# A change to a kernel

A Trainium2 kernel in raw Bass. Each change is traced through the code before it is run; then its result is given, and at the end why.

## The inputs

From the reference program:

~~~python
D_MODEL = 2048
BATCH = 1
SEQ = 256
DEPTH = 1
GRID_W = 64
CTX_LEN = 256
HEAD_DIM = 128
N_Q_HEADS = 16
N_KV_HEADS = 4
Q_PER_KV = N_Q_HEADS // N_KV_HEADS
ATTN_WIDTH = N_Q_HEADS * HEAD_DIM
KV_WIDTH = N_KV_HEADS * HEAD_DIM
N_FOURIER_GROUPS = 4
FOURIER_GROUP_DIM = 256
FOURIER_WIDTH = N_FOURIER_GROUPS * FOURIER_GROUP_DIM
N_BRANCHES = 2
Q_END = ATTN_WIDTH
K_END = Q_END + KV_WIDTH
V_END = K_END + KV_WIDTH
F_END = V_END + FOURIER_WIDTH
IN_WIDTH = F_END + N_BRANCHES * D_MODEL
D_FF = 4 * D_MODEL
N_MOD = 6
Q_BLOCK = 128
ROPE_THETA = 10000.0
ROPE_AXIS_PAIRS = HEAD_DIM // 4
EPS = 1e-6
kernel_name = 'hybrid_gqa_fnet_adaln_prefix_block'
_drawn_inputs = setup_inputs
def setup_inputs(seed: int = 0) -> dict:
    key = jax.random.key(seed)
    ks = jax.random.split(key, 17)
    def nrm(k, shape, scale):
        return jax.random.normal(k, shape, dtype=jnp.float32) * scale
    return {
        'x': nrm(ks[0], (BATCH, SEQ, D_MODEL), 1.0),
        'c': nrm(ks[1], (BATCH, D_MODEL), 1.0),
        'ctx': nrm(ks[2], (BATCH, CTX_LEN, D_MODEL), 1.0),
        'c_ctx': nrm(ks[3], (D_MODEL,), 1.0),
        'w_ada': nrm(ks[4], (DEPTH, D_MODEL, N_MOD * D_MODEL), 0.5 * D_MODEL ** -0.5),
        'b_ada': nrm(ks[5], (DEPTH, N_MOD * D_MODEL), 0.02),
        'norm1_g': 1.0 + nrm(ks[6], (DEPTH, D_MODEL), 0.02),
        'w_in': nrm(ks[7], (DEPTH, D_MODEL, IN_WIDTH), D_MODEL ** -0.5),
        'q_norm_g': 1.0 + nrm(ks[8], (DEPTH, HEAD_DIM), 0.02),
        'k_norm_g': 1.0 + nrm(ks[9], (DEPTH, HEAD_DIM), 0.02),
        'w_attn_o': nrm(ks[10], (DEPTH, ATTN_WIDTH, D_MODEL), ATTN_WIDTH ** -0.5),
        'w_fourier': nrm(ks[11], (DEPTH, FOURIER_WIDTH, D_MODEL), FOURIER_WIDTH ** -0.5),
        'w_out': nrm(ks[12], (DEPTH, D_MODEL, D_MODEL), D_MODEL ** -0.5),
        'norm2_g': 1.0 + nrm(ks[13], (DEPTH, D_MODEL), 0.02),
        'w1': nrm(ks[14], (DEPTH, D_MODEL, D_FF), D_MODEL ** -0.5),
        'w2': nrm(ks[15], (DEPTH, D_FF, D_MODEL), D_FF ** -0.5),
        'final_norm_g': 1.0 + nrm(ks[16], (D_MODEL,), 0.02),
    }
def setup_inputs(seed=0):
    import zlib
    import numpy as np
    out = dict(_drawn_inputs(seed))
    spreads = {}
    factors = {'ctx': 6.324,
     'norm1_g': 8.0,
     'q_norm_g': 8.0,
     'k_norm_g': 8.0,
     'norm2_g': 5.904,
     'final_norm_g': 2.914}
    for name, (base, spread) in spreads.items():
        noise = np.random.default_rng([zlib.crc32(name.encode()), seed]).standard_normal(out[name].shape)
        drawn = base * np.exp(spread * noise) if base else spread * noise
        out[name] = jnp.asarray(drawn.astype(out[name].dtype))
    for name, factor in factors.items():
        out[name] = (out[name] * factor).astype(out[name].dtype)
    return out
~~~

## The kernel

This version passes the check below. Parts that the changes do not touch are left out, as marked.

~~~python
from contextlib import ExitStack
import numpy as np
import concourse.bass as bass
from concourse import mybir
F32 = mybir.dt.float32
F32R = mybir.dt.float32r
ALU = mybir.AluOpType
ACT = mybir.ActivationFunctionType
AX = mybir.AxisListType
P = 128
D = 2048
T = 256
TB = T // P
KT = D // P
HD = 128
NH = 16
NKV = 4
QPK = NH // NKV
DFF = 4 * D
FW = 1024
FG = 256
NE = FG // 2 + 1
NO = FG // 2 - 1
NC = 1024
HC = 512
EPS = 1e-6
SCALE = HD ** -0.5
K0, V0, FO0, GA0, GF0 = 2048, 2560, 3072, 4096, 6144
RAW = 8
SPL = 4
AHEAD = 2
AHEAD_MODS = 2
GROUPS = 4
QUARTERS = 4
KV = [kind + str(q) for q in range(QUARTERS) for kind in "KV"]
CHUNKS = [(name, 2) for name in KV]
CHUNKS += [("F", 16), ("Q0", 16), ("Q1", 16), ("GA0", 16), ("GA1", 16),
          ("GF0", 16), ("GF1", 16), ("A0", 16), ("B0", 8), ("A1", 16), ("B1", 8), ("O0", 16), ("O1", 16)]
CI = {name: i for i, (name, _) in enumerate(CHUNKS)}
MODS = [kind + str(q) for q in range(QUARTERS) for kind in "SC"]
TWO_BLOCKS = KV + MODS
MOD_BANK = {"S": 4, "C": 7}
KV_BEHIND = [20, 24, 28, 34, 36, 40, 44, 50, 52, 56, 64, 64, 64, 64, 64, 64]
KV_TILES = [(name, n) for name in KV for n in range(2)]
# ... lines 45 to 51 left out
MODS_END = 1 + max(m for m, (name, _) in enumerate(TILES) if name in MODS)
for _name, _n in CHUNKS[len(KV):]:
    TILES += [(_name, k) for k in range(_n)]
LAST = {name: m for m, (name, _) in enumerate(TILES)}
FIRST = {name: TILES.index((name, 0)) for name in LAST}
M1 = len(TILES)
N1 = DFF // NC
M2 = M1 + N1 * KT
N2 = DFF // P * (D // NC)
CI1 = len(CHUNKS)
SPLITS = [m for m, (name, _) in enumerate(TILES) if name not in MODS]
NTH = {m: n for n, m in enumerate(SPLITS)}
SLOT_OF = {m: n % SPL for m, n in NTH.items()}
BEFORE = {m: SPLITS[n - SPL] if n >= SPL else None for m, n in NTH.items()}
W1 = len(SPLITS)
KV_AT = SPLITS[:len(KV_TILES)]
SPLIT_AHEAD = 2
SPLIT_AT = {16: [KV_AT[0]], 18: [KV_AT[1]]}
# ... lines 70 to 74 left out
GATE_ENDS = [LAST[name] for name in ("GA0", "GA1", "GF0", "GF1")]
# ... lines 76 to 82 left out
ADA_COLS = [6, 7, 8, 9, 4, 5, 10, 11]
SPLIT_POS = {m: p for p, tiles in SPLIT_AT.items() for m in tiles}
FETCH_AT = {KV_AT[0]: 14.5, KV_AT[1]: 16.5} | {m: SPLIT_POS[m] + 0.5 for m in KV_AT[2:]}
FETCH = sorted(range(M1), key=lambda m: FETCH_AT.get(m, m))
STREAM = []
ADA_AT = {}
ADA_END = {}
def pace(m):
    name, k = TILES[m]
    if m <= MODS_END:
        return 0.0
    if name == "F" or name == "B1" or (name == "GA0" and k < 10):
        return 0.6
    if (name == "Q1" and k < 6) or (name == "O0" and k < 8):
        return 0.8
    return 1.0
PER_UNIT = 128.0 / sum(pace(m) for m in range(M1 - 5))
# ... lines 100 to 112 left out
STREAM_AT = {("M", m): i for i, (kind, m, _) in enumerate(STREAM) if kind == "M"}
def quarter_end(q):
    return LAST[f"C{q}"]
MODULATE = {quarter_end(q) + 2: 2 * q for q in range(QUARTERS)}
MODULATE |= {19: 1} | {FIRST[f"K{q}"]: 2 * q + 1 for q in range(1, QUARTERS)}
KV_OUT = {FIRST[f"V{q}"]: f"K{q}" for q in range(QUARTERS)}
KV_OUT |= {FIRST[f"K{q + 1}" if q + 1 < QUARTERS else "F"]: f"V{q}" for q in range(QUARTERS)}
TAB_LOAD, TAB_K = FIRST["S2"] + 4, FIRST["C2"] + 2
MOD_COLS = {LAST[name] + (3 if name[0] == "S" else 2 if name in ("C1", "C2") else 1): p for p, name in enumerate(MODS)}
MOD_ADD = {LAST[name] + (5 if name[0] == "S" else 2): p for p, name in enumerate(MODS)}
XTR = {2 + n: [("x", n)] for n in range(4)} | {6 + n: [("c", n), ("x", 4 + n)] for n in range(4)}
# ... lines 124 to 126 left out
FOUR_LO = {FIRST["Q0"] + 10 + g: g for g in range(4)}
K_SQUARES = {LAST[f"K{QUARTERS - 1}"] + 1 + t: t for t in range(4)}
K_ROPE = {FIRST["F"] + (0, 2, 5, 8)[t]: t for t in range(4)}
KTR = {FIRST["F"] + 11 + t: t for t in range(4)}
SQ_Q = {FIRST["Q0"] + 16 + g: (0, g) for g in range(4)} | {FIRST["Q1"] + 17 + 2 * g: (1, g) for g in range(4)}
ROPE_Q = {FIRST["Q0"] + 17 + g: (0, g) for g in range(4)} | {FIRST["Q1"] + 19 + 2 * g: (1, g) for g in range(4)}
QTR = {FIRST["Q0"] + 19 + g: (0, g) for g in range(4)} | {FIRST["Q1"] + 21 + 2 * g: (1, g) for g in range(4)}
UNITS = NH * TB
SLOT0 = FIRST["Q1"] + 8
SLOTS = {SLOT0 + 2 * u: u for u in range(UNITS + 3)}
OH = {SLOT0 + 2 * UNITS + 1 + g: g for g in range(4)}
OL = {SLOT0 + 2 * (UNITS + 2) + g: g for g in range(4)}
MTR = {FIRST["B0"] + 10 + g: (0, g) for g in range(4)} | {FIRST["O0"] + 1 + g: (1, g) for g in range(4)}
ROWS_FIRST = (0, 2, 1, 3)
LAST_BANKS = (0, 2, 4, 6, 1, 3, 5, 7)
POOL_ADDS = (1, 3, 5)
SQUARES2 = (0, 1, 2, 3, 4, 6, 5, 7)
XS_NOW = 3
XS_PARTS = [[(0, NC), (NC, D)], [(0, HC), (HC, NC), (NC, D)]]
G1_LOAD, G2_LOAD = FIRST["Q0"] + 24, FIRST["A0"] + 4
X_LOAD = {FIRST["B1"] + 4 + 4 * i: i for i in range(4)}
ADA_SUM = {m + 1: (jc, 0) for m, jc in ADA_END.items() if jc < 6} | {m + 6: (jc, 1) for m, jc in ADA_END.items() if jc in (4, 5)}
GATE2 = [("ada", jc, half) for jc in (6, 7) for half in range(2)]
MISC = [("vec", 0)]
# ... lines 151 to 168 left out
MISC_AT, _uses = {}, {4: 0, 5: 0, 6: 0, 7: 0}
# ... lines 170 to 182 left out
HI = [("f", g) for g in range(4)] + [("o", g) for g in range(4)]
HI += [("m", k) for k in MTR.values()] + [("xs", f) for f in (0, 1, 3, 5, 7, 9, 11, 13, 15)]
HI_AT = {key: i + 1 for i, key in enumerate(HI)}
def block_program(nc, x, c, ctx_, c_ctx, w_ada, b_ada, norm1_g, w_in, q_norm_g, k_norm_g,
                  w_attn_o, w_fourier, w_out, norm2_g, w1, w2, final_norm_g,
                  identity, pairs, dft, rope_c, rope_s, out):
    with ExitStack() as stack:
# ... lines 190 to 197 left out
        def place(name, shape, dt, region, skip=0):
            return nc.alloc_sbuf_tensor_at(name, shape, dt, offset=where[region] + skip)
        def little(name, shape, dt=F32):
            t = nc.alloc_sbuf_tensor_at(name, shape, dt, offset=small[0])
            n = 4
            for d in shape[1:]:
                n *= d
            small[0] += (n + 31) // 32 * 32
            return t
        raw = place("raw", [P, RAW, NC], F32, "raw")
        wh = place("wh", [P, SPL, NC], F32R, "wh")
        wl = place("wl", [P, SPL, NC], F32R, "wl")
# ... lines 210 to 214 left out
        cT = [place(f"cT{i}", [P, KT, T], F32R, "c", i * 16384) for i in range(2)]
        oS = [place("oS0", [P, KT, T], F32R, "q"), place("oS1", [P, KT, T], F32R, "kv")]
        mT = [place(f"mT{i}", [P, KT, T], F32R, "h", i * 16384) for i in range(2)]
        h2T = [place(f"h2T{i}", [P, KT, T], F32R, "h", i * 16384) for i in range(2)]
        yT = [place(f"yT{i}", [P, FW // P, T], F32R, "f", i * 8192) for i in range(2)]
        hidS = [place(f"hidS{i}", [P, 2, 2, T], F32R, "f", 8192 + i * 4096) for i in range(2)]
        xt = place("xt", [P, TB, D], F32, "x")
        ct = place("ct", [P, TB, D], F32, "kv")
# ... lines 223 to 246 left out
        hs = place("hs", [P, TB, NC], F32, "f")
        hmod2 = place("hmod2", [P, 2, 2, T], F32, "f", 8192)
        hid = place("hid", [P, DFF // P, T], F32, "x")
        g1row = place("g1row", [P, D], F32, "g1")
        dft_sb = place("dft_sb", [P, TB, 3 * FG], F32, "g1")
        ropeC = place("ropeC", [P, TB, HD], F32, "g1", TB * 3 * FG * 4)
        ropeS = place("ropeS", [P, TB, HD], F32, "g1", TB * (3 * FG + HD) * 4)
# ... lines 254 to 290 left out
        bank = [stack.enter_context(nc.psum_tensor(f"bank{i}", [P, HC], F32)) for i in range(8)]
        def hi_slot(m):
            return wh[:, SLOT_OF[m], :]
        def lo_slot(m):
            return wl[:, SLOT_OF[m], :]
        def wait_x2(eng, i):
            n = sum(j <= i for j in POOL_ADDS)
            if i in POOL_ADDS:
                eng.wait_ge(x2_pool, n)
            else:
                eng.wait_ge(x2_ready, i + 1 - n)
        def last_part(t_all, b):
            n, half, t = b // 4, b // 2 % 2, b % 2
            return t_all[:, t, n * NC + half * HC:n * NC + (half + 1) * HC]
        def sem(name):
            return stack.enter_context(nc.semaphore(name))
# ... lines 307 to 311 left out
        raw_full = [sem(f"raw_full{i}") for i in range(RAW)]
# ... lines 313 to 332 left out
        wl_done = sem("wl_done")
        gemm_done = sem("gemm_done")
        bank_full = sem("bank_full")
        bank_free = sem("bank_free")
        misc_full = {b: sem(f"misc_full{b}") for b in (5, 6, 7)}
        misc_free = {b: sem(f"misc_free{b}") for b in (5, 6, 7)}
# ... lines 339 to 361 left out
        h2_lo = sem("h2_lo")
        hT_full = sem("hT_full")
        hid_ready = sem("hid_ready")
        hs_hi = sem("hs_hi")
        hs_lo = sem("hs_lo")
        z_full = sem("z_full")
        gz_ready = sem("gz_ready")
# ... lines 369 to 372 left out
        block = stack.enter_context(nc.Block())
        def misc_wait_full(eng, key):
            b, n = MISC_AT[key]
            eng.wait_ge(misc_full[b], n + 1)
            return bank[b]
        def misc_wait_freed(eng, key):
            b, n = MISC_AT[key]
            eng.wait_ge(misc_free[b], n + 1)
        def wait_bank(eng, ci, last, b):
            if b < 3:
                eng.wait_ge(bank_full, 3 * ci + b + 1)
            else:
                eng.wait_ge(gemm_done, last + 1)
        @block.sync
        def _(sp):
            def slot_free(s):
                if s < RAW:
                    return
                kind, a, k = STREAM[s - RAW]
                if kind == "M" and TILES[a][0] in MODS:
                    sp.wait_ge(gemm_done, a + 1)
                elif kind == "M":
                    sp.wait_ge(wl_done, NTH[a] + 1)
                else:
                    sp.wait_ge(mac_step, a * KT + k + 1)
            def tile_source(m):
                name, k = TILES[m]
# ... lines 400 to 413 left out
            for n in range(4):
                t, source = ((xt, x), (ct, ctx_))[n // 2]
                sp.dma_start(t[:, n % 2, :], source[n % 2 * P:(n % 2 + 1) * P, :]).then_inc(tokens_in[n], 16)
            for s, (kind, a, k) in enumerate(STREAM):
                if kind == "M" and a == G1_LOAD:
                    b, n = MISC_AT["four2", 3]
                    sp.wait_ge(misc_full[b], n + 1)
                    sp.dma_start(g1row[:], b_ada[2 * D:3 * D].partition_broadcast(P)).then_inc(g1_in, 16)
                if kind == "M" and a == G2_LOAD:
                    sp.wait_ge(pv_done, UNITS)
                    sp.dma_start(g2row[:], b_ada[5 * D:6 * D].partition_broadcast(P)).then_inc(g2_in, 16)
                if kind == "M" and a in X_LOAD:
                    n, t = divmod(X_LOAD[a], TB)
                    sp.wait_ge(gemm_done, LAST["A1"] + 1)
                    sp.dma_start(x1[:, t, n * NC:(n + 1) * NC], x[t * P:(t + 1) * P, n * NC:(n + 1) * NC]).then_inc(xr_in, 16)
                slot_free(s)
                if kind == "M":
# ... lines 431 to 434 left out
                if kind == "M" and TILES[a][0] in TWO_BLOCKS:
                    dst = dst.rearrange("p (t n) -> p t n", t=2)
                sp.dma_start(dst, src).then_inc(raw_full[s % RAW], 16)
            def load_w1(i, k):
                s = S1 + k
                if isinstance(i, int) and i == 0 and k < RAW:
                    slot_free(s)
                else:
                    sp.wait_ge(wl_done, i * KT + (W1 + k - RAW + 1))
                sp.dma_start(raw[:, s % RAW, :], w1[k * P:(k + 1) * P, bass.ts(i, NC)])\
                    .then_inc(raw_full[s % RAW], 16)
            for k in range(KT):
                load_w1(0, k)
            with nc.sync.Fori(1, N1) as i:
                for k in range(KT):
                    load_w1(i, k)
            with nc.sync.Fori(0, N2 // 8) as g:
                for j in range(8):
                    sp.wait_ge(wl_done, g * 8 + (W2 + j - RAW + 1))
                    sp.dma_start(raw[:, (S1 + j) % RAW, :],
                                 w2[bass.ds(g * 512 + (j // 2) * P, P), (j % 2) * NC:(j % 2 + 1) * NC])\
                        .then_inc(raw_full[(S1 + j) % RAW], 16)
            sp.wait_ge(x1_ready, 8)
            sp.dma_start(fgrow[:], final_norm_g.partition_broadcast(P)).then_inc(fg_in, 16)
            for b in range(TB):
                for half in range(2):
                    part = slice(half * NC, (half + 1) * NC)
                    sp.wait_ge(res_ready, 2 * b + half + 1)
                    sp.dma_start(out[b * P:(b + 1) * P, part], res[:, b, part]).then_inc(stored, 16)
            sp.wait_ge(stored, 16 * 2 * TB)
        @block.gpsimd
        def _(pool):
# ... lines 467 to 471 left out
            def then(ins):
                steps[0] += 1
                ins.then_inc(pool_step, 1)
                pool.wait_ge(pool_step, steps[0])
            def rstd(result, total, mean, width, n):
                then(nc.gpsimd.tensor_scalar(mean, total, 1.0 / width, EPS, ALU.mult, ALU.add))
                return nc.gpsimd.tensor_tensor(result, mean, half_neg[:, 0:n], ALU.pow)
# ... lines 479 to 486 left out
            for ch in range(2):
# ... lines 488 to 490 left out
                then(nc.gpsimd.tensor_scalar(qs[:, ch, :], rsq[:, ch, :], SCALE, None, ALU.mult))
                nc.gpsimd.tensor_scalar(nqs[:, ch, :], qs[:, ch, :], -1.0, None, ALU.mult).then_inc(rstd_ready, 1)
            for parts, result, seen, early, n in ((ss1, rs1, sq1_ready, (5, 7), 4), (ss2, rs2, sq2_ready, (3, 7), 6)):
                for t in range(TB):
# ... lines 495 to 511 left out
        def _(act):
# ... lines 513 to 520 left out
            def token_squares(n):
                t = (xt, ct)[n // 2]
                act.wait_ge(tokens_in[n], 16)
                if n:
                    act.wait_ge(sqx_ready, n)
                nc.scalar.activation(junk_x[:], t[:, n % 2, :], ACT.Square, accum_out=ssx[:, n:n + 1])\
                    .then_inc(sqx_ready, 1)
# ... lines 528 to 536 left out
            def split_hi(slot_wait, s, slot, n_raw):
                act.wait_ge(raw_full[s % RAW], n_raw)
                if slot_wait is not None:
                    act.wait_ge(gemm_done, slot_wait)
                nc.scalar.activation(slot, raw[:, s % RAW, :], ACT.Copy).then_inc(wh_done, 1)
            def modulate_hi(k):
                for vv, dst in enumerate((hT, cT)):
                    n = 2 * k + vv
                    act.wait_ge(h_tmp, 2 * n + 2)
                    nc.scalar.activation(dst[0][:, 2 * k:2 * k + 2, :], hmod[:, vv, :, :], ACT.Copy).then_inc(h_hi, 1)
            def evacuate(name, func, dest, banks=range(4), **kw):
                for b in banks:
                    wait_bank(act, CI[name], LAST[name], b)
                    nc.scalar.activation(dest(b), bank[b][:], func, **kw).then_inc(bank_free, 1)
            def cut(t, col):
                return lambda b: t[:, b % 2, col + b // 2 * HC:col + (b // 2 + 1) * HC]
            def squares(src, junk, total, seen, n):
                for h in range(4):
                    if n + h:
                        act.wait_ge(seen, n + h)
                    nc.scalar.activation(junk(h), src(h), ACT.Square, accum_out=total(h)).then_inc(seen, 1)
            def gate_out(m, banks):
                name, ch = TILES[m][0], int(TILES[m][0][2])
                if name == "GA0":
                    misc_wait_full(act, ("q", (1, 3)))
                evacuate(name, ACT.Tanh, cut(gateA if name[1] == "A" else gateF, ch * NC), banks, scale=0.5)
            def post(m):
# ... lines 564 to 675 left out
                for ch in range(2):
                    if m == LAST[f"O{ch}"]:
                        for i, b in enumerate(ROWS_FIRST if ch else range(4)):
# ... lines 679 to 685 left out
                            for key in {1: GATE2[:1], 2: GATE2[1:2], 3: GATE2[2:]}.get(i, []) if ch else []:
                                _, jc, half = key
                                bank_g = misc_wait_full(act, key)
                                nc.scalar.activation(acc[:, jc % 2, half * HC:(half + 1) * HC], bank_g[:], ACT.Copy)\
                                    .then_inc(misc_free[MISC_AT[key][0]], 1)
            def modulate2_hi(g):
                def high(j0, j1):
                    nc.scalar.activation(h2T[0][:, 2 * g + j0:2 * g + j1, :], hmod2[:, g % 2, j0:j1, :], ACT.Copy)\
                        .then_inc(hi_done, 1)
                if g == 0:
                    act.wait_ge(h2_tmp, 1)
                    high(0, 1)
                misc_wait_freed(act, ("xs", g))
                high(1 if g == 0 else 0, 2)
            for m in range(M1):
# ... lines 701 to 709 left out
                if m in MODULATE:
                    modulate_hi(MODULATE[m])
            def hi_1(i, k):
                s = S1 + k
                split_hi(i * KT + (M1 + k - SPL + 1), s, wh[:, k % SPL, :], i * (16 * KT // RAW) + 16 * (s // RAW + 1))
            def hidden(i, g):
                act.wait_ge(hT_full, i * 4 + (g + 1))
                nc.scalar.activation(hid[:, bass.ds(i * 8 + 2 * g, 2), :], bank[4 + g][:].rearrange("p (f t) -> p f t", f=2),
                                     ACT.Square).then_inc(hid_ready, 1)
            for k in range(KT):
                hi_1(0, k)
                if k < AHEAD:
                    post(M1 - AHEAD + k)
                if k == AHEAD - 1:
                    for g in range(XS_NOW):
                        modulate2_hi(g)
                if XS_NOW <= k < 8:
                    modulate2_hi(k)
            with nc.scalar.Fori(1, N1) as i:
                for k in range(KT):
                    hi_1(i, k)
                    if 3 <= k < 7:
                        hidden(i - 1, k - 3)
            def hi_2(g, j):
                s = S1 + j
                if j % 4 == 0:
                    q = j // 4
                    if not (isinstance(g, int) and g == 0):
                        act.wait_ge(gemm_done, g * 8 + (M2 + j - 4))
                    nc.scalar.activation(hidS[0][:, q, :, :], hid[:, bass.ds(g * 4 + 2 * q, 2), :], ACT.Copy)\
                        .then_inc(hs_hi, 1)
                split_hi(g * 8 + (M2 + j - SPL + 1), s, wh[:, j % SPL, :],
                         g * (16 * 8 // RAW) + 16 * ((s + (M2 - M1)) // RAW + 1))
            for j in range(8):
                hi_2(0, j)
                if j == 1:
                    for g in range(4):
                        hidden(N1 - 1, g)
            with nc.scalar.Fori(1, N2 // 8) as g:
                for j in range(8):
                    hi_2(g, j)
# ... lines 751 to 759 left out
        def _(dve):
            steps = [0]
            def then(ins):
                steps[0] += 1
                ins.then_inc(dve_step, 1)
                dve.wait_ge(dve_step, steps[0])
# ... lines 766 to 780 left out
            def rope_tables(which):
                pair = gq[:, which, :].rearrange("p (j two) -> p j two", two=2)
                for t in range(TB):
                    then(nc.vector.tensor_tensor(tabC[:, t, :], ropeC[:, t, :], gq[:, which, :], ALU.mult))
                    s_in = ropeS[:, t, :].rearrange("p (j two) -> p j two", two=2)
                    s_out = tabS[:, t, :].rearrange("p (j two) -> p j two", two=2)
                    for e in range(2):
                        then(nc.vector.tensor_tensor(s_out[:, :, e], s_in[:, :, e], pair[:, :, 1 - e], ALU.mult))
# ... lines 789 to 823 left out
            def split_lo(n_wh, s, hi, lo):
                dve.wait_ge(wh_done, n_wh)
                nc.vector.tensor_tensor(lo, raw[:, s % RAW, :], hi.bitcast(F32), ALU.subtract)\
                    .then_inc(wl_done, 1)
# ... lines 828 to 843 left out
            def rotate(src, dst, t, n):
                c_b = tabC[:, t, :].unsqueeze(1).to_broadcast([P, n, HD])
                s_b = tabS[:, t, :].rearrange("p (j two) -> p j two", two=2)
                s4 = src.rearrange("p (h j two) -> p h j two", h=n, two=2)
                d4 = dst.rearrange("p (h j two) -> p h j two", h=n, two=2)
                for e in range(2):
                    then(nc.vector.tensor_tensor(d4[:, :, :, e], s4[:, :, :, 1 - e],
                                                 s_b[:, :, e].unsqueeze(1).to_broadcast([P, n, HD // 2]), ALU.mult))
                s3 = src.rearrange("p (h d) -> p h d", h=n)
                then(nc.vector.tensor_tensor(s3, s3, c_b, ALU.mult))
                return nc.vector.tensor_tensor(dst, dst, src, ALU.add)
            def cut(t, col):
                return lambda b: t[:, b % 2, col + b // 2 * HC:col + (b // 2 + 1) * HC]
            def post(m):
# ... lines 858 to 947 left out
                for ch in range(2):
# ... lines 949 to 965 left out
                    if m == LAST[f"O{ch}"]:
                        dve.wait_ge(xr_in, 16 * 4)
                        for i, b in enumerate(ROWS_FIRST if ch else range(4)):
# ... lines 969 to 975 left out
                            part = cut(x1, ch * NC)(b)
                            nc.vector.tensor_tensor(part, part, scr[:, i, :], ALU.add).then_inc(x1_ready, 1)
                if m in MTR:
                    ch, g = MTR[m]
# ... lines 980 to 982 left out
                    nc.vector.scalar_tensor_tensor(mT[1][:, f:f + 2, :].rearrange("p f t -> p (f t)"), b[:], 0.5,
                                                   mT[0][:, f:f + 2, :].rearrange("p f t -> p (f t)").bitcast(F32),
                                                   ALU.mult, ALU.subtract)\
                        .then_inc(misc_free[MISC_AT["m", (ch, g)][0]], 1)
            def modulate2(g):
                b = misc_wait_full(dve, ("xs", g))
                if g >= 2:
                    dve.wait_ge(h2_lo, g)
                for j, done in ((0, h2_tmp), (1, misc_free[MISC_AT["xs", g][0]])):
                    f = 2 * g + j
                    nc.vector.tensor_scalar(hmod2[:, g % 2, j, :], b[:, j * T:(j + 1) * T], gain2[:, f:f + 1],
                                            mods2[:, 0, f:f + 1], ALU.mult, ALU.add).then_inc(done, 1)
            def modulate2_lo(g):
                def low(j0, j1):
                    dve.wait_ge(hi_done, HI_AT["xs", 2 * g + j1 - 1])
                    nc.vector.tensor_tensor(h2T[1][:, 2 * g + j0:2 * g + j1, :], hmod2[:, g % 2, j0:j1, :],
                                            h2T[0][:, 2 * g + j0:2 * g + j1, :].bitcast(F32), ALU.subtract).then_inc(h2_lo, 1)
                dve.wait_ge(h2_tmp, g + 1)
                if g == 0:
                    low(0, 1)
                misc_wait_freed(dve, ("xs", g))
                low(1 if g == 0 else 0, 2)
            def add_up(name):
                for b in range(4):
                    part = {"K": kraw, "V": v}[name[0]][:, b, :]
                    wait_bank(dve, CI[name], LAST[name], b)
                    dve.wait_ge(bank_free, 4 * (CI[name] - 2) + b + 1)
                    nc.vector.tensor_tensor(part, part, bank[b][:], ALU.add).then_inc(bank_free, 1)
            for m in range(M1):
                if m in KV_OUT and KV_OUT[m] not in ("K0", "V0"):
# ... lines 1013 to 1021 left out
                for before in POSTS.get(m, []):
                    post(before)
            def lo_1(i, k):
                split_lo(i * KT + (W1 + k + 1), S1 + k, wh[:, k % SPL, :], wl[:, k % SPL, :])
            def relu(i):
                for b in range(4):
                    if b < 3:
                        dve.wait_ge(bank_full, i * 3 + (3 * CI1 + b + 1))
                    else:
                        dve.wait_ge(gemm_done, i * KT + (M1 + KT))
                    if b == 0:
                        if not (isinstance(i, int) and i == 0):
                            dve.wait_ge(hT_full, i * 4)
                    nc.vector.tensor_scalar(hs[:, b % 2, b // 2 * HC:(b // 2 + 1) * HC], bank[b][:], 0.0, None, ALU.max)\
                        .then_inc(bank_free, 1)
            for k in range(KT):
                lo_1(0, k)
                if k < AHEAD:
                    post(M1 - AHEAD + k)
# ... lines 1041 to 1061 left out
                        misc_wait_freed(dve, key)
                    part = g2row[:, half * NC:(half + 1) * NC]
                    then(nc.vector.tensor_tensor(part, part, acc[:, half, :], ALU.add))
            with nc.vector.Fori(1, N1) as i:
                for k in range(KT):
                    lo_1(i, k)
                    if k == 1:
                        relu(i - 1)
            def lo_2(g, j):
                if j % 4 == 0:
                    q = j // 4
                    dve.wait_ge(hs_hi, g * 2 + (q + 1))
                    nc.vector.tensor_tensor(hidS[1][:, q, :, :], hid[:, bass.ds(g * 4 + 2 * q, 2), :],
                                            hidS[0][:, q, :, :].bitcast(F32), ALU.subtract).then_inc(hs_lo, 1)
                split_lo(g * 8 + (W2 + j + 1), S1 + j, wh[:, j % SPL, :], wl[:, j % SPL, :])
            for j in range(8):
                lo_2(0, j)
                if j == 1:
                    relu(N1 - 1)
            with nc.vector.Fori(1, N2 // 8) as g:
                for j in range(8):
                    lo_2(g, j)
            for i, b in enumerate(LAST_BANKS):
# ... lines 1085 to 1090 left out
                then(ins)
                nc.vector.tensor_tensor(last_part(x1, b), last_part(x1, b), scr2[:, b, :], ALU.add).then_inc(x2_ready, 1)
            dve.wait_ge(fg_in, 16)
            wait_x2(dve, 7)
# ... lines 1095 to 1102 left out
        def _(pe):
            def misc_take(key):
                b, n = MISC_AT[key]
                if n:
                    pe.wait_ge(misc_free[b], n)
                return bank[b], misc_full[b]
            def products(b, terms, start, stop):
                for j, (a_hi, a_lo, w_hi, w_lo) in enumerate(terms):
                    first, last = start and j == 0, stop and j == len(terms) - 1
                    nc.tensor.matmul(bank[b][:], a_hi, w_hi, start=first, stop=False)
                    nc.tensor.matmul(bank[b][:], a_hi, w_lo, start=False, stop=False)
                    ins = nc.tensor.matmul(bank[b][:], a_lo, w_hi, start=False, stop=last)
                return ins
            def tile_products(a, k, slot, banks, start, stop, free=None):
                for n, b in enumerate(banks):
                    half, t = n // 2, n % 2
                    if free is not None:
                        pe.wait_ge(bank_free, free + n)
                    w = slice(half * HC, (half + 1) * HC)
                    cols_t = slice(t * P, (t + 1) * P)
                    ins = products(b, [(a[0][:, k, cols_t], a[1][:, k, cols_t], wh[:, slot, w], wl[:, slot, w])], start, stop)
                    if n == 3:
                        ins.then_inc(gemm_done, 1)
                    elif stop:
                        ins.then_inc(bank_full, 1)
            pe.wait_ge(ident_in, 32)
            pe.wait_ge(vec_in, 96)
# ... lines 1130 to 1133 left out
            def token_transposes(key, src, f0):
                b, full = misc_take(key)
                for n in range(4):
                    f, t = f0 + n // 2, n % 2
                    ins = nc.tensor.transpose(b[:, n * P:(n + 1) * P], src[:, t, f * P:(f + 1) * P], ident[:])
                ins.then_inc(full, 1)
# ... lines 1140 to 1244 left out
            for m, (name, k) in enumerate(TILES):
# ... lines 1246 to 1251 left out
                if name in MODS:
# ... lines 1253 to 1257 left out
                    for j in range(2):
                        kk = 2 * k + j
                        rows_k = slice(kk % GROUPS * P // GROUPS, (kk % GROUPS + 1) * P // GROUPS)
                        ins = nc.tensor.matmul(bank[MOD_BANK[name[0]]][rows_k, :], cc32[:, kk, :],
                                               raw[:, s % RAW, j * HC:(j + 1) * HC],
                                               start=(kk < GROUPS), stop=(kk >= KT - GROUPS))
                    ins.then_inc(gemm_done, 1)
                elif name in KV:
                    for t in range(4):
                        if k == 0 and CI[name]:
                            pe.wait_ge(bank_free, 4 * CI[name] - 3 + t)
                        a = hT if t < TB else cT
                        cols_t = slice(t % 2 * P, (t % 2 + 1) * P)
# ... lines 1271 to 1273 left out
                        if t == 3:
                            ins.then_inc(gemm_done, 1)
                        elif last:
                            ins.then_inc(bank_full, 1)
                else:
                    a = {"A": oS, "B": yT, "O": mT}.get(name[0], hT)
# ... lines 1280 to 1284 left out
                    if name[0] == "O" and k % 2 == 0 and name == "O0":
                        misc_wait_freed(pe, ("m", divmod(k // 2, 4)))
                    if m == M1 - 2:
                        continue
                    if m == M1 - 1:
                        for i, b in enumerate(ROWS_FIRST):
# ... lines 1291 to 1293 left out
                            if i < 3:
                                ins.then_inc(bank_full, 1)
                        ins.then_inc(gemm_done, 2)
                    else:
                        tile_products(a, k, m % SPL, range(4), k == 0, last, 4 * CI[name] - 3 if k == 0 else None)
                hook(m)
            def xs_transposes(g):
                pe.wait_ge(xs_ready, 3 if g < 2 else 4 if g < 4 else 5)
                token_transposes(("xs", g), xs, 2 * g)
# ... lines 1303 to 1308 left out
            for g in range(XS_NOW):
                xs_transposes(g)
            pe.wait_ge(bank_free, 4 * CI1)
            def first_product(i, k):
                pe.wait_ge(wl_done, i * KT + (W1 + k + 1))
                if isinstance(i, int) and i == 0 and (k == 1 or k % 2 == 0):
                    pe.wait_ge(h2_lo, k + 1 if k < 2 else 2 + k // 2)
                tile_products(h2T, k, k % SPL, range(4), k == 0, k == KT - 1,
                              i * 4 + (4 * CI1 - 3) if k == 0 else None)
            def hidden_transposes(i, g):
                if g == 0:
                    pe.wait_ge(bank_free, i * 4 + 4 * (CI1 + 1))
                if isinstance(i, int) and i == 0:
                    if g in (1, 2, 3):
                        pe.wait_ge(misc_free[4 + g], _uses[4 + g])
                else:
                    pe.wait_ge(hid_ready, i * 4 + (g - 3))
                for n in range(4):
                    f, t = 2 * g + n // 2, n % 2
                    ins = nc.tensor.transpose(bank[4 + g][:, n * P:(n + 1) * P], hs[:, t, f * P:(f + 1) * P], ident[:])
                ins.then_inc(hT_full, 1)
            for k in range(KT):
                first_product(0, k)
                if XS_NOW + k < 8:
                    xs_transposes(XS_NOW + k)
            for k in range(KT):
                first_product(1, k)
                if 1 <= k < 5:
                    hidden_transposes(0, k - 1)
            with nc.tensor.Fori(2, N1) as i:
                for k in range(KT):
                    first_product(i, k)
                    if 1 <= k < 5:
                        hidden_transposes(i - 1, k - 1)
            for g in range(4):
                hidden_transposes(N1 - 1, g)
            def second_product(g, j, start):
                if j % 4 == 0:
                    pe.wait_ge(hs_lo, g * 2 + (j // 4 + 1))
                pe.wait_ge(wl_done, g * 8 + (W2 + j + 1))
                n = j % 2
                if start and j == 0:
                    pe.wait_ge(bank_free, 4 * (CI1 + N1))
                if start and j == 1:
                    pe.wait_ge(hid_ready, 4 * N1)
                q, e = divmod(j // 2, 2)
                tile_products([hidS[0][:, q, :, :], hidS[1][:, q, :, :]], e, j % SPL, range(4 * n, 4 * n + 4),
                              start and j < 2, False)
# ... lines 1357 to 1364 left out
            def last_products(b, blocks, stop):
                n, w, cols_t = b // 4, slice(b // 2 % 2 * HC, (b // 2 % 2 + 1) * HC), slice(b % 2 * P, (b % 2 + 1) * P)
                return products(b, [(hidS[0][:, 1, e, cols_t], hidS[1][:, 1, e, cols_t], wh[:, 2 * e + n, w],
                                     wl[:, 2 * e + n, w]) for e in blocks], False, stop)
            early = LAST_BANKS[:4]
            for b in early:
                pe.wait_ge(wl_done, W2 + N2 - 3 + b // 4)
                last_products(b, [0], False)
            for b in LAST_BANKS:
                if b in early:
                    pe.wait_ge(wl_done, W2 + N2 - 1 + b // 4)
                last_products(b, [1] if b in early else [0, 1], True).then_inc(z_full, 1)
def constants():
# ... lines 1378 to 1387 left out
    return {
        "identity": np.eye(P, dtype=np.float32),
        "pairs": np.tile(np.eye(P // GROUPS, 2, dtype=np.float32), (GROUPS, 1)),
# ... lines 1391 to 1394 left out
INPUTS = ["x", "c", "ctx", "c_ctx", "w_ada", "b_ada", "norm1_g", "w_in", "q_norm_g", "k_norm_g", "w_attn_o",
          "w_fourier", "w_out", "norm2_g", "w1", "w2", "final_norm_g"]
def kernel(**inputs):
# ... lines 1398 to 1407 left out
    for name, a in arrays.items():
        args.append(nc.dram_tensor(name, a.shape, mybir.dt.from_np(a.dtype), kind="ExternalInput").ap())
    out = nc.dram_tensor("out_0", (T, D), F32, kind="ExternalOutput").ap()
# ... lines 1411 to 1414 left out
~~~

## The check

Each version is built for the chip and then run in the instruction-level simulator with its race detector on. The run must end, and the outputs must be finite and agree with the reference within bounds. A version can fail by a data race, a semaphore race, a deadlock, NaN or inf, wrong values, a read of memory that it has not written, or a refusal by the build. The simulator fills memory that was never written with NaN and refuses most reads of bytes that still belong to an earlier tile.

## Change 1, to the kernel above

~~~diff
--- before.py
+++ after.py
@@ -216,6 +216,7 @@
         oS = [place("oS0", [P, KT, T], F32R, "q"), place("oS1", [P, KT, T], F32R, "kv")]
         mT = [place(f"mT{i}", [P, KT, T], F32R, "h", i * 16384) for i in range(2)]
         h2T = [place(f"h2T{i}", [P, KT, T], F32R, "h", i * 16384) for i in range(2)]
+        h2S = place("h2S", [P, 2, KT, T], F32R, "h")
         yT = [place(f"yT{i}", [P, FW // P, T], F32R, "f", i * 8192) for i in range(2)]
         hidS = [place(f"hidS{i}", [P, 2, 2, T], F32R, "f", 8192 + i * 4096) for i in range(2)]
         xt = place("xt", [P, TB, D], F32, "x")
@@ -247,6 +248,7 @@
         hs = place("hs", [P, TB, NC], F32, "f")
         hmod2 = place("hmod2", [P, 2, 2, T], F32, "f", 8192)
         hid = place("hid", [P, DFF // P, T], F32, "x")
+        fsum = place("fsum", [P, 2, 4, T], F32, "f")
         g1row = place("g1row", [P, D], F32, "g1")
         dft_sb = place("dft_sb", [P, TB, 3 * FG], F32, "g1")
         ropeC = place("ropeC", [P, TB, HD], F32, "g1", TB * 3 * FG * 4)
@@ -362,6 +364,8 @@
         h2_lo = sem("h2_lo")
         hT_full = sem("hT_full")
         hid_ready = sem("hid_ready")
+        fsum_done = sem("fsum_done")
+        fsum_ready = sem("fsum_ready")
         hs_hi = sem("hs_hi")
         hs_lo = sem("hs_lo")
         z_full = sem("z_full")
@@ -441,8 +445,13 @@
                     slot_free(s)
                 else:
                     sp.wait_ge(wl_done, i * KT + (W1 + k - RAW + 1))
-                sp.dma_start(raw[:, s % RAW, :], w1[k * P:(k + 1) * P, bass.ts(i, NC)])\
-                    .then_inc(raw_full[s % RAW], 16)
+                if isinstance(i, int) and i == 0:
+                    dst, src = raw[:, s % RAW, :], w1[k * P:(k + 1) * P, 0:NC]
+                else:
+                    half, kk = divmod(k, KT // 2)
+                    dst = raw[:, s % RAW, :].rearrange("p (t n) -> p t n", t=2)
+                    src = w1[kk * 2 * P:(kk + 1) * 2 * P, bass.ds(i * NC + half * HC, HC)].rearrange("(t p) n -> p t n", p=P)
+                sp.dma_start(dst, src).then_inc(raw_full[s % RAW], 16)
             for k in range(KT):
                 load_w1(0, k)
             with nc.sync.Fori(1, N1) as i:
@@ -712,10 +721,14 @@
             def hi_1(i, k):
                 s = S1 + k
                 split_hi(i * KT + (M1 + k - SPL + 1), s, wh[:, k % SPL, :], i * (16 * KT // RAW) + 16 * (s // RAW + 1))
-            def hidden(i, g):
-                act.wait_ge(hT_full, i * 4 + (g + 1))
-                nc.scalar.activation(hid[:, bass.ds(i * 8 + 2 * g, 2), :], bank[4 + g][:].rearrange("p (f t) -> p f t", f=2),
+            def hidden(g):
+                act.wait_ge(hT_full, g + 1)
+                nc.scalar.activation(hid[:, 2 * g:2 * g + 2, :], bank[4 + g][:].rearrange("p (f t) -> p f t", f=2),
                                      ACT.Square).then_inc(hid_ready, 1)
+            def square_sum(i, half):
+                act.wait_ge(fsum_ready, i * 2 + (half - 1))
+                nc.scalar.activation(hid[:, bass.ds(i * 8 + 4 * half, 4), :], fsum[:, half, :, :], ACT.Square)\
+                    .then_inc(hid_ready, 1)
             for k in range(KT):
                 hi_1(0, k)
                 if k < AHEAD:
@@ -725,11 +738,19 @@
                         modulate2_hi(g)
                 if XS_NOW <= k < 8:
                     modulate2_hi(k)
-            with nc.scalar.Fori(1, N1) as i:
+            for k in range(KT):
+                hi_1(1, k)
+                if 3 <= k < 7:
+                    hidden(k - 3)
+                if k == 11:
+                    square_sum(1, 0)
+            with nc.scalar.Fori(2, N1) as i:
                 for k in range(KT):
                     hi_1(i, k)
-                    if 3 <= k < 7:
-                        hidden(i - 1, k - 3)
+                    if k == 3:
+                        square_sum(i - 1, 1)
+                    if k == 11:
+                        square_sum(i, 0)
             def hi_2(g, j):
                 s = S1 + j
                 if j % 4 == 0:
@@ -742,9 +763,8 @@
                          g * (16 * 8 // RAW) + 16 * ((s + (M2 - M1)) // RAW + 1))
             for j in range(8):
                 hi_2(0, j)
-                if j == 1:
-                    for g in range(4):
-                        hidden(N1 - 1, g)
+                if j == 3:
+                    square_sum(N1 - 1, 1)
             with nc.scalar.Fori(1, N2 // 8) as g:
                 for j in range(8):
                     hi_2(g, j)
@@ -1023,17 +1043,26 @@
                     post(before)
             def lo_1(i, k):
                 split_lo(i * KT + (W1 + k + 1), S1 + k, wh[:, k % SPL, :], wl[:, k % SPL, :])
-            def relu(i):
+            def relu():
                 for b in range(4):
-                    if b < 3:
-                        dve.wait_ge(bank_full, i * 3 + (3 * CI1 + b + 1))
-                    else:
-                        dve.wait_ge(gemm_done, i * KT + (M1 + KT))
-                    if b == 0:
-                        if not (isinstance(i, int) and i == 0):
-                            dve.wait_ge(hT_full, i * 4)
+                    wait_bank(dve, CI1, M1 + KT - 1, b)
                     nc.vector.tensor_scalar(hs[:, b % 2, b // 2 * HC:(b // 2 + 1) * HC], bank[b][:], 0.0, None, ALU.max)\
                         .then_inc(bank_free, 1)
+            def add_halves(i, half):
+                if isinstance(i, int) and i == 1:
+                    dve.wait_ge(hT_full, 4)
+                else:
+                    dve.wait_ge(hid_ready, i * 2 + (half + 1))
+                for f in range(4):
+                    if f < 3:
+                        dve.wait_ge(bank_full, i * 6 + (3 * CI1 - 3 + 3 * half + f + 1))
+                    else:
+                        dve.wait_ge(gemm_done, i * KT + (M1 + 8 * half + 8))
+                    b = bank[4 * half + f]
+                    nc.vector.tensor_reduce(fsum[:, half, f, :], b[:].rearrange("p (v t) -> p t v", v=2), AX.X, ALU.add)\
+                        .then_inc(fsum_done, 1)
+                dve.wait_ge(fsum_done, i * 8 + (4 * half - 4))
+                nc.vector.tensor_scalar(fsum[:, half, :, :], fsum[:, half, :, :], 0.0, None, ALU.max).then_inc(fsum_ready, 1)
             for k in range(KT):
                 lo_1(0, k)
                 if k < AHEAD:
@@ -1062,11 +1091,19 @@
                         misc_wait_freed(dve, key)
                     part = g2row[:, half * NC:(half + 1) * NC]
                     then(nc.vector.tensor_tensor(part, part, acc[:, half, :], ALU.add))
-            with nc.vector.Fori(1, N1) as i:
+            for k in range(KT):
+                lo_1(1, k)
+                if k == 1:
+                    relu()
+                if k == 9:
+                    add_halves(1, 0)
+            with nc.vector.Fori(2, N1) as i:
                 for k in range(KT):
                     lo_1(i, k)
                     if k == 1:
-                        relu(i - 1)
+                        add_halves(i - 1, 1)
+                    if k == 9:
+                        add_halves(i, 0)
             def lo_2(g, j):
                 if j % 4 == 0:
                     q = j // 4
@@ -1077,7 +1114,7 @@
             for j in range(8):
                 lo_2(0, j)
                 if j == 1:
-                    relu(N1 - 1)
+                    add_halves(N1 - 1, 1)
             with nc.vector.Fori(1, N2 // 8) as g:
                 for j in range(8):
                     lo_2(g, j)
@@ -1309,48 +1346,62 @@
             for g in range(XS_NOW):
                 xs_transposes(g)
             pe.wait_ge(bank_free, 4 * CI1)
-            def first_product(i, k):
-                pe.wait_ge(wl_done, i * KT + (W1 + k + 1))
-                if isinstance(i, int) and i == 0 and (k == 1 or k % 2 == 0):
+            def first_product(k):
+                pe.wait_ge(wl_done, W1 + k + 1)
+                if k == 1 or k % 2 == 0:
                     pe.wait_ge(h2_lo, k + 1 if k < 2 else 2 + k // 2)
-                tile_products(h2T, k, k % SPL, range(4), k == 0, k == KT - 1,
-                              i * 4 + (4 * CI1 - 3) if k == 0 else None)
-            def hidden_transposes(i, g):
+                tile_products(h2T, k, k % SPL, range(4), k == 0, k == KT - 1, 4 * CI1 - 3 if k == 0 else None)
+            def hidden_transposes(g):
                 if g == 0:
-                    pe.wait_ge(bank_free, i * 4 + 4 * (CI1 + 1))
-                if isinstance(i, int) and i == 0:
-                    if g in (1, 2, 3):
-                        pe.wait_ge(misc_free[4 + g], _uses[4 + g])
+                    pe.wait_ge(bank_free, 4 * (CI1 + 1))
                 else:
-                    pe.wait_ge(hid_ready, i * 4 + (g - 3))
+                    pe.wait_ge(misc_free[4 + g], _uses[4 + g])
                 for n in range(4):
                     f, t = 2 * g + n // 2, n % 2
                     ins = nc.tensor.transpose(bank[4 + g][:, n * P:(n + 1) * P], hs[:, t, f * P:(f + 1) * P], ident[:])
                 ins.then_inc(hT_full, 1)
+            def feature_product(i, k):
+                half, kk = divmod(k, KT // 2)
+                slot = k % SPL
+                pe.wait_ge(wl_done, i * KT + (W1 + k + 1))
+                for f in range(4):
+                    out = bank[4 * half + f]
+                    if kk == 0:
+                        if not (isinstance(i, int) and i == 1):
+                            pe.wait_ge(fsum_done, i * 8 + (4 * half + f - 15))
+                        elif half:
+                            pe.wait_ge(hid_ready, f + 1)
+                        else:
+                            pe.wait_ge(bank_free, 4 * CI1 + f + 1)
+                    for j in range(2):
+                        cols_f = slice(j * HC + f * P, j * HC + (f + 1) * P)
+                        block = 2 * kk + j
+                        nc.tensor.matmul(out[:].rearrange("p (v t) -> p v t", v=2), wh[:, slot, cols_f], h2S[:, :, block, :],
+                                         start=(block == 0), stop=False)
+                        ins = nc.tensor.matmul(out[:, 0:T], wl[:, slot, cols_f], h2T[0][:, block, :],
+                                               start=False, stop=(block == KT - 1))
+                    if f == 3:
+                        ins.then_inc(gemm_done, 1)
+                    elif kk == KT // 2 - 1:
+                        ins.then_inc(bank_full, 1)
             for k in range(KT):
-                first_product(0, k)
+                first_product(k)
                 if XS_NOW + k < 8:
                     xs_transposes(XS_NOW + k)
             for k in range(KT):
-                first_product(1, k)
+                feature_product(1, k)
                 if 1 <= k < 5:
-                    hidden_transposes(0, k - 1)
+                    hidden_transposes(k - 1)
             with nc.tensor.Fori(2, N1) as i:
                 for k in range(KT):
-                    first_product(i, k)
-                    if 1 <= k < 5:
-                        hidden_transposes(i - 1, k - 1)
-            for g in range(4):
-                hidden_transposes(N1 - 1, g)
+                    feature_product(i, k)
             def second_product(g, j, start):
                 if j % 4 == 0:
                     pe.wait_ge(hs_lo, g * 2 + (j // 4 + 1))
                 pe.wait_ge(wl_done, g * 8 + (W2 + j + 1))
                 n = j % 2
-                if start and j == 0:
-                    pe.wait_ge(bank_free, 4 * (CI1 + N1))
-                if start and j == 1:
-                    pe.wait_ge(hid_ready, 4 * N1)
+                if start and j < 2:
+                    pe.wait_ge(fsum_done, 8 * (N1 - 2) + 4 * (j + 1))
                 q, e = divmod(j // 2, 2)
                 tile_products([hidS[0][:, q, :, :], hidS[1][:, q, :, :]], e, j % SPL, range(4 * n, 4 * n + 4),
                               start and j < 2, False)
~~~

### Trace

1. Hunks in order.
- `h2S` [P,2,KT,T] F32R at "h": a second name over `h2T[0]` and `h2T[1]`.
- `fsum` [P,2,4,T] F32 at "f": 8192 bytes, the same bytes as `hs` [P,TB,NC].
- New semaphores `fsum_done`, `fsum_ready`.
- `load_w1`: for i≥1 a tile is two row blocks by 512 columns.
- ACT: `hidden(g)` only for chunk 0; new `square_sum`; i=1 peeled; `hi_2(0,·)` calls `square_sum(7,1)` at j==3.
- DVE: `relu()` only for chunk 0; new `add_halves` (reduce PSUM into `fsum`, max in place); i=1 peeled.
- PE: `feature_product` for i≥1 into banks 0-3 (half 0) and 4-7 (half 1); `hidden_transposes` only for chunk 0; `second_product` start waits become `fsum_done`.

2. Shapes and values. N1=8, KT=16. For k, `half, kk = divmod(k, 8)`; `raw[p,t,n] = w1[(2kk+t)*128+p, i*1024+half*512+n]`. `cols_f` = j*512+f*128 picks row block 2kk+j = `block`, features half*512+f*128. The moving operand `h2S[:, :, block, :]` is [P,2,256], 512 columns, one bank: hi·hi in columns 0:256, hi·lo in 256:512. The second matmul adds lo·hi into 0:256. `start=(block == 0)` sits only on the first matmul, which writes the whole bank, so one group per bank. The reduce over v sums both halves into `fsum[:, half, f, :]`, and `hid` index i*8+4*half+f is that feature block. The arithmetic matches.

3. Who writes `h2S`? Nothing under that name. `h2T[i]` sits at i*16384 and each is 16*256*4 = 16384 bytes, so `h2S[:,0]` is `h2T[0]` and `h2S[:,1]` is `h2T[1]`, written by `modulate2_hi` and `modulate2_lo`. `first_product(14)` waits `h2_lo` ≥ 2+7 = 9, all nine increments, and each `low` waited on `hi_done`. Both halves are complete before `feature_product(1,0)`. The bytes are right and ordered; whether a read under an overlaid name is refused rests on no printed line, and it stays as a risk.

4. `fsum` over `hs`. The readers of `hs` are the four transposes groups, each incrementing `hT_full`. `add_halves(1,0)` waits `hT_full` ≥ 4 before the first reduce. `add_halves(i - 1, 1)` in the loop has a register i, so takes `hid_ready` ≥ (i-1)*2+2. At i=2 that is 4: the four `hidden` squares, each behind `hT_full`. The overlay is closed. `hmod2` and `hidS` start at 8192, past `fsum`.

5. `hid_ready` counts: 4 from `hidden`, then `square_sum(i,half)` brings it to 2i+3+half: (1,0)→5, (1,1)→6, (2,0)→7, (7,1)→18. `add_halves(i,half)` overwrites what `square_sum(i-1,half)` read, needing 2i+1+half; the line waits `i * 2 + (half + 1)`. They agree: (2,0) 5, (2,1) 6, (7,1) 16.

6. `fsum_ready`: `add_halves(i,half)` is number 2(i-1)+half+1 = 2i+half-1, as `square_sum` waits. The in-place max waits `fsum_done` ≥ 8i+4half-4: (1,0) 4, (1,1) 8, (7,1) 56, each the count after its own four reduces, which guards the same-engine read after write that the Trainium skill, VectorE: DVE Perf Modes, says needs a semaphore.

7. `bank_full`: after chunk 0 it stands at 3*CI1+3. Each half adds 3 at kk=7, so (i,half,f) reaches 3*CI1+3+6(i-1)+3half+f+1 = 6i+3*CI1-3+3half+f+1, the printed value. `gemm_done` gains one per k; tile k=8half+7 gives M1+16i+8half+8, also as printed.

8. Bank reuse on PE at kk==0. The reduce (i-1,half,f) leaves `fsum_done` at 8(i-2)+4half+f+1 = 8i+4half+f-15, matching. For i=1 half 0, `relu()` frees bank f at 4*CI1+f+1. For i=1 half 1, `hid_ready` ≥ f+1 means `hidden(f)` has read bank 4+f. `second_product`: j=0 waits 8*6+4 = 52, the reduces of (7,0); j=1 waits 56, those of (7,1). All eight banks are covered.

9. Deadlock? PE at (i,8) needs reduce (i-1,1), issued by DVE after `lo_1(i,1)`, which needs `hid_ready` from `square_sum(i-2,1)` at ACT (i-1,3), long past. ACT `square_sum(i-1,1)` at k=3 waits on that DVE step, which needs `gemm_done` of (i-1,15). `add_halves(i,0)` at k=9 needs PE (i,7), fed by `lo_1(i,7)`; `hi_1(i,9)` needs tile k=5 done. `hidden(g)` at k=3+g needs transposes after PE (1,1+g), and `hidden_transposes(0)` needs `relu()` after `lo_1(1,1)`. At the tail `add_halves(7,1)` follows `lo_2(0,1)` and needs nothing of the second product. No cycle appears.

10. Removed waits. `relu`'s `hT_full` wait is moot with one call. The `bank_free`/`hid_ready` waits of `second_product` are replaced as in step 8. What remains is the visibility of `hid` to its readers.

11. Readers of `hid`. `hi_2(g,j)` at j%4==0 reads `hid[:, g*4+2q : +2]` on ACT with no `hid_ready` wait; `lo_2` reads the same after `hs_hi`. N2//8 = 16 groups. Blocks 60-63 are written by `square_sum(7,1)` at j==3 of g=0 and read at g=15. Is the same-engine read ordered? `hi_2(g≥1,j)` waits `gemm_done` ≥ 8g+M2+j-4. Previously that chain passed through PE's `hid_ready` ≥ 4*N1 wait, which is removed. Now who waits for `hid_ready` 17 or 18? The highest wait left is 16 in `add_halves(7,1)`. Blocks 56-59 (17) and 60-63 (18) need another chain.

12. That chain. Later ACT instructions increment `wh_done` and `hs_hi`; DVE waits on them, increments `wl_done`, PE waits and increments `gemm_done`, and ACT waits on it. The Trainium skill, PSUM — Partial Sum Buffer, states the ScalarE queue is strict FIFO with updates firing at completion. The Square at j=3 precedes `split_hi` of j=4, whose completion reaches ACT again by g=1 through `wl_done` and `gemm_done`. The read at g=14 and 15 therefore follows a completion of a later ACT instruction. This closes provided an ACT increment covers earlier ACT instructions; the page states issue order, not completion order, so a small doubt remains.

13. g=0 reads blocks 0-3: `add_halves(1,1)` waited `hid_ready` ≥ 4, and ACT waited `fsum_ready` after it. Blocks up to count 16 are covered through `fsum_ready` ≥ 14 at `square_sum(7,1)`.

14. `hid` lies in "x" and is first written by `hidden` at i=1, k=3, the same position as before. Operands are legal: F32R stationary of 128 columns, one PSUM input per reduce, F32 outputs, register slices already of the `bass.ds` kind. The two-block DMA names each element once.

15. Weighing. Every count agrees, no cycle forms, and values match. Two doubts remain, neither certain: the read of `h2S` under a new name, ordered by `pe.wait_ge(h2_lo, ...)` reaching 9, and the reads of `hid` blocks 56-63, which no `hid_ready` wait names and which rest on `act.wait_ge(gemm_done, g * 8 + (M2 + j - 4))` behind later ACT increments. The latter is the riskiest access; the forecast is a pass, with a race report as the likeliest failure.

Verdict before the run: it passes the check (chance of passing: 62 in 100).

### Result

The version read memory that it had not written, or went out of bounds.

~~~text
RuntimeError: Attempt to read data for sbuf tensor h2S_66 (id: 23) accessed memory that's potentially conflicting with
  - h2T0_64 (line 199, 
~~~

## Trying a fix

Step 3 named this risk: the cut message refuses a read of `h2S_66` because `h2T0_64`, a separate allocation, holds those bytes. The new `h2S` allocation set it off. The repair needs one allocation, with `h2T[0]` and `h2T[1]` as slices of it; `fsum` is written under its own name.

~~~diff
--- before.py
+++ after.py
@@ -216,6 +216,6 @@
         oS = [place("oS0", [P, KT, T], F32R, "q"), place("oS1", [P, KT, T], F32R, "kv")]
         mT = [place(f"mT{i}", [P, KT, T], F32R, "h", i * 16384) for i in range(2)]
-        h2T = [place(f"h2T{i}", [P, KT, T], F32R, "h", i * 16384) for i in range(2)]
         h2S = place("h2S", [P, 2, KT, T], F32R, "h")
+        h2T = [h2S[:, i, :, :] for i in range(2)]
         yT = [place(f"yT{i}", [P, FW // P, T], F32R, "f", i * 8192) for i in range(2)]
         hidS = [place(f"hidS{i}", [P, 2, 2, T], F32R, "f", 8192 + i * 4096) for i in range(2)]
~~~

Writers and readers now name one tensor, at unchanged addresses. Slicing an access pattern again has a precedent: `second_product` passes `hidS[0][:, q, :, :]`, which `tile_products` slices. No semaphore count or space total changes. A fault hidden so far may show: `hid` blocks 56-63 have no direct `hid_ready` wait, and columns 256:512 of each bank never receive a matmul with `stop` set. A pass is likelier than not. Chance of passing: 73 in 100.

The patched version passed the check.

The run confirms that `h2S` is now readable under the name that is written; the patched version was not run on a chip. Addresses, instructions and waits stay as they were, so the patch only quiets the check and gives up nothing of the change. The forecast's "never receive a matmul with `stop` set" is false of every bank: chunk 0's last `tile_products` sets it over 512 columns in banks 0 to 3, and `last_products` does so in all eight at the end. It holds within `feature_product`.

## Why change 1 failed

The description of the check gives the rule: the simulator refuses most reads of bytes that still belong to an earlier tile. Before the change, the reads of these bytes in `first_product` went through `h2T`, the name under which `modulate2_hi` and `modulate2_lo` write them.

By the code, only the checker objects: `first_product(14)` waits for `h2_lo` to reach 9, each increment behind `hi_done`. On a chip: not run.

The trace in hindsight. Step 3 found the fault and did not follow it. It said that "whether a read under an overlaid name is refused rests on no printed line". That was false: the description of the check states the refusal, and `place` calls `alloc_sbuf_tensor_at` anew for each name. The forecast of a pass then took correct, ordered bytes to be enough.

Step 15 was wrong to call this doubt uncertain and to rank it below the reads of `hid` blocks 56 to 63. The patched version keeps those reads and their waits unchanged, and the race detector did not report them; that settles nothing about the chip. The counts in steps 5 to 8 hold on a recount (18, 56 and 52 among them).

To carry over. When a change places a new tensor name over bytes that another name writes, look for a write under the new name before its first read; if there is none, the simulator refuses most such reads even when the semaphores order them.
